# A change to a kernel

A Trainium2 kernel in raw Bass. Each change is traced through the code before it is run; then its result is given, and at the end why.

## The inputs

From the reference program:

~~~python
D_MODEL = 1024
BATCH = 1
SEQ = 512
DEPTH = 1
MLA_HEADS = 8
MLA_NOPE = 64
MLA_ROPE = 32
MLA_V = 64
MLA_QK = MLA_NOPE + MLA_ROPE
MLA_Q_RANK = 384
MLA_KV_RANK = 256
ROPE_THETA = 10000.0
NSA_HEADS = 8
NSA_KV_HEADS = 2
NSA_GROUP = NSA_HEADS // NSA_KV_HEADS
NSA_HEAD_DIM = 64
N_BRANCH = 3
CMP_BLOCK = 32
CMP_STRIDE = 16
CMP_HIDDEN = 128
SEL_BLOCK = 64
SEL_TOP_N = 16
WINDOW = 512
FORCE_SCORE = 1e4
REL_BUCKETS = 32
REL_MAX_DIST = 128
D_FF = 4 * D_MODEL
Q_BLOCK = 128
SEL_Q_BLOCK = 64
EPS = 1e-6
MLA_OUT = MLA_HEADS * MLA_V
NSA_OUT = NSA_HEADS * NSA_HEAD_DIM
MIX_WIDTH = MLA_OUT + NSA_OUT
IN_SPLIT_SIZES = (MLA_Q_RANK, MLA_KV_RANK, MLA_ROPE, NSA_HEADS * NSA_HEAD_DIM,
                  2 * N_BRANCH * NSA_KV_HEADS * NSA_HEAD_DIM, N_BRANCH * NSA_HEADS)
D_IN = sum(IN_SPLIT_SIZES)
kernel_name = "hymba_mla_nsa_hybrid_block"
_drawn_inputs = setup_inputs
def setup_inputs(seed: int = 0) -> dict:
    key = jax.random.key(seed)
    ks = jax.random.split(key, 21)
    L = DEPTH
    def nrm(k, shape, scale):
        return jax.random.normal(k, shape, jnp.float32) * scale
    def gain(k, shape):
        return 1.0 + 0.01 * jax.random.normal(k, shape, jnp.float32)
    return {
        "x": nrm(ks[0], (BATCH, SEQ, D_MODEL), 1.0),
        "ln1_g": gain(ks[1], (L, D_MODEL)),
        "w_in": nrm(ks[2], (L, D_MODEL, D_IN), D_MODEL ** -0.5),
        "mla_cq_norm_g": gain(ks[3], (L, MLA_Q_RANK)),
        "mla_ckv_norm_g": gain(ks[4], (L, MLA_KV_RANK)),
        "mla_w_uq": nrm(ks[5], (L, MLA_Q_RANK, MLA_HEADS * MLA_QK), MLA_Q_RANK ** -0.5),
        "mla_w_ukv": nrm(ks[6], (L, MLA_KV_RANK, MLA_HEADS * (MLA_NOPE + MLA_V)), MLA_KV_RANK ** -0.5),
        "mla_q_gain": gain(ks[7], (L, MLA_QK)),
        "mla_k_gain": gain(ks[8], (L, MLA_QK)),
        "nsa_q_gain": gain(ks[9], (L, NSA_HEAD_DIM)),
        "nsa_k_gain": gain(ks[10], (L, N_BRANCH, NSA_HEAD_DIM)),
        "nsa_cmp_pe": nrm(ks[11], (L, 2, CMP_BLOCK, NSA_HEAD_DIM), 0.1),
        "nsa_cmp_w1": nrm(ks[12], (L, 2, CMP_BLOCK * NSA_HEAD_DIM, CMP_HIDDEN), (CMP_BLOCK * NSA_HEAD_DIM) ** -0.5),
        "nsa_cmp_w2": nrm(ks[13], (L, 2, CMP_HIDDEN, NSA_HEAD_DIM), CMP_HIDDEN ** -0.5),
        "rel_bias": nrm(ks[14], (REL_BUCKETS, NSA_HEADS), 0.5),
        "grp_norm_mla": gain(ks[15], (L, MLA_OUT)),
        "grp_norm_nsa": gain(ks[16], (L, NSA_OUT)),
        "w_o": nrm(ks[17], (L, MIX_WIDTH, D_MODEL), MIX_WIDTH ** -0.5),
        "ln2_g": gain(ks[18], (L, D_MODEL)),
        "w_up": nrm(ks[19], (L, D_MODEL, D_FF), D_MODEL ** -0.5),
        "w_down": nrm(ks[20], (L, D_FF, D_MODEL), D_FF ** -0.5),
    }
def setup_inputs(seed=0):
    import zlib
    import numpy as np
    out = dict(_drawn_inputs(seed))
    spreads = {}
    factors = {'ln1_g': 4.749,
     'mla_cq_norm_g': 8.0,
     'mla_ckv_norm_g': 7.623,
     'mla_q_gain': 8.0,
     'mla_k_gain': 8.0,
     'nsa_q_gain': 8.0,
     'nsa_k_gain': 8.0,
     'grp_norm_mla': 8.0,
     'grp_norm_nsa': 8.0,
     'ln2_g': 7.643}
    for name, (base, spread) in spreads.items():
        noise = np.random.default_rng([zlib.crc32(name.encode()), seed]).standard_normal(out[name].shape)
        drawn = base * np.exp(spread * noise) if base else spread * noise
        out[name] = __import__('jax').numpy.asarray(drawn.astype(out[name].dtype))
    for name, factor in factors.items():
        out[name] = (out[name] * factor).astype(out[name].dtype)
    return out
~~~

## The kernel

This version passes the check below. Parts that the changes do not touch are left out, as marked.

~~~python
from contextlib import ExitStack
import concourse.bass as bass
import numpy as np
from concourse import mybir
F32 = mybir.dt.float32
F32R = mybir.dt.float32r
ALU = mybir.AluOpType
ACT = mybir.ActivationFunctionType
AX = mybir.AxisListType
P = 128
D_MODEL, SEQ, D_FF = 1024, 512, 4096
NT = SEQ // P
KD = D_MODEL // P
HEADS = 8
NOPE, ROPE, QK, VD = 64, 32, 96, 64
Q_RANK, KV_RANK = 384, 256
HD = 64
CMP_BLOCK, CMP_STRIDE, CMP_HIDDEN = 32, 16, 128
N_CMP = SEQ // CMP_STRIDE - 1
NC = 32
# ... lines 21 to 34 left out
def weight_pieces():
    out = []
    def add(what, count, width, split=True):
# ... lines 38 to 52 left out
PIECES = weight_pieces()
PIECE_AT = {(what, i): n for n, (what, i, _, _) in enumerate(PIECES)}
# ... lines 55 to 60 left out
VEC = NEAR + FAR
class Signal:
# ... lines 63 to 65 left out
    def mark(self, key=0):
        self.count += self.step
        self.known[self.name, key] = self.count
        return self.sem, self.step
    def at(self, key=0):
# ... lines 71 to 80 stand in the diff
ROW_END = [unit_of(r, 3) for r in range(len(ROWS))]
DENSE = [("cq", t) for t in range(NT)] + [("ckv", t) for t in range(NT)]
# ... lines 83 to 89 stand in the diff
def last_user(piece):
    what, i, _, _ = PIECES[piece]
# ... lines 92 to 105 stand in the diff
    if _what == "wo" and PIECES[_n][1] < RING:
        SPLIT_AT_UNIT.setdefault(N_MLA + 20 + 3 * PIECES[_n][1], []).append(_n)
    elif _g in (("nq", NT - 1), ("nkv", NT - 1)):
        SPLIT_AT_UNIT.setdefault(1 + unit_of(ROWS.index(_g), PIECES[SPLITS[_m]][1]), []).append(_n)
    elif _g in _early:
        SPLIT_AFTER.setdefault(DENSE[DENSE.index(_g) - 1], []).append(_n)
# ... lines 112 to 123 left out
def build(nc, a, out, known):
    with ExitStack() as ctx:
        base = (nc.sbuf_base + 63) // 64 * 64
        top = [base]
        def place(name, cols, dt=F32, at=None, parts=P):
            off = top[0] if at is None else at
            if at is None:
                top[0] += cols * 4
            assert off + cols * 4 <= nc.sbuf_usable_end, (name, off)
            return nc.alloc_sbuf_tensor_at(name, [parts, cols], dt, offset=off)[:, :]
# ... lines 134 to 141 left out
        act_hi = place("act_hi", KD * SEQ, F32R).rearrange("p (k s) -> p k s", k=KD)
        act_lo = place("act_lo", KD * SEQ, F32R).rearrange("p (k s) -> p k s", k=KD)
# ... lines 144 to 173 left out
        r_mk = r_mla + NT * HEADS * P * 4
        gain_c = place("gain_c", Q_RANK + KV_RANK, at=r_mk)
        onehot = place("onehot", VEC, at=r_mk + 2560, parts=33)
        bias_vec = place("bias_vec", VEC, at=r_mk + 2560 + VEC * 4, parts=8)
        c_hi = place("c_hi", 5 * SEQ, F32R, at=r_bias).rearrange("p (k s) -> p k s", k=5)
        c_lo = place("c_lo", 5 * SEQ, F32R, at=r_bias + 5 * SEQ * 4).rearrange("p (k s) -> p k s", k=5)
        ln_row = place("ln_row", 2 * D_MODEL, at=r_work).rearrange("p (b n) -> p b n", b=2)
        ln_sq = place("ln_sq", D_MODEL, at=r_work + 8192)
        qk_row = place("qk_row", 2 * HEADS * QK, at=r_work).rearrange("p (b n) -> p b n", b=2)
        qk_out = place("qk_out", HEADS * QK, at=r_work + 6144)
        qk_sq = place("qk_sq", HEADS * QK, at=r_work + 9216)
# ... lines 185 to 190 stand in the diff
        hid_k = place("hid_k", 2 * NC, at=r_mk + 15488)
        kc_row = place("kc_row", HD, at=r_mk + 15744, parts=64)
        kc_sq = place("kc_sq", HD, at=r_mk + 16000, parts=64)
        r_mv = r_mk + 16384
        gain_grp = place("gain_grp", D_MODEL, at=r_mv)
        gain_ln2 = place("gain_ln2", D_MODEL, at=r_mv + 4096)
        mix_row = place("mix_row", 2 * 512, at=r_mla + 8192).rearrange("p (b n) -> p b n", b=2)
        gate_t = place("gate_t", SEQ, at=r_mla + 13824, parts=24)
# ... lines 199 to 203 left out
        def const(name, parts=P):
            at, n = CONST_AT[name]
            return consts[0:parts, at:at + n]
# ... lines 207 to 219 left out
        ss_mix, rs_mix = stat(2 * NT), stat(2 * NT)
        pe_col, kc_ss, kc_rs = stat(2), stat(1), stat(1)
        banks = [psum(f"bank{i}") for i in range(8)]
        D, T, S, O = banks[0:2], banks[2:4], banks[4:6], banks[6:8]
        TD = T + D
# ... lines 225 to 232 left out
        dense_done, turned = signal("dense_done"), signal("turned")
        scores, half_scored, mixed = signal("scores"), signal("half_scored"), signal("mixed")
        squares, copied, turn_hi = signal("squares"), signal("copied"), signal("turn_hi")
        probs, relu_done, a_hi_done = signal("probs"), signal("relu_done"), signal("a_hi_done")
        act_pt, exp_small = signal("act_pt"), signal("exp_small")
        summed, scaled, turn_lo = signal("summed"), signal("scaled"), signal("turn_lo")
        lows, dve_pt, o_used = signal("lows"), signal("dve_pt"), signal("o_used")
        dve_step, x2_done, sq_done, a_lo_done = signal("dve_step"), signal("x2_done"), signal("sq_done"), signal("a_lo_done")
# ... lines 241 to 243 left out
        def bank_of(kind, key):
            return known.get(("bank", kind, key), 0)
# ... lines 246 to 250 left out
        def used_by(n):
            what, i, _, _ = PIECES[n]
            last = {"uq": Q_RANK // P, "ukv": KV_RANK // P}.get(what, 4)
# ... lines 254 to 282 left out
        def _(pool):
# ... lines 284 to 292 left out
            for name, tab in (("g_q", tab_q), ("g_k", tab_k)):
                g = const(name)
                for n, lo, hi in ((0, 0, NOPE), (NOPE, NOPE, QK), (QK, NOPE + 16, QK), (QK + 16, NOPE, NOPE + 16)):
                    w = hi - lo
                    gain = g[:, lo:hi].unsqueeze(1).to_broadcast([P, NT, w])
                    if n == 0:
                        ins = pool.tensor_scalar(tab[:, :, 0:w], gain, 1.0, 1.0, ALU.mult, ALU.mult)
                    else:
                        ins = pool.tensor_tensor(tab[:, :, n:n + w], gain, rope[:, :, n - NOPE:n - NOPE + w], ALU.mult)
# ... lines 302 to 317 left out
            for name, tab in (("uq", tab_q), ("ukv", tab_k)):
                for t in range(NT):
# ... lines 320 to 322 left out
                    if name == "ukv":
                        pool.tensor_scalar(ss, ss, ss_kr[:, t:t + 1], 1.0, ALU.add, ALU.mult).then_inc(*pool_step.mark(("kr", t)))
# ... lines 325 to 330 left out
                    for lo, src in ((0, NOPE + 16), (16, NOPE)):
                        sin = tab[:, t, QK + lo:QK + lo + 16].unsqueeze(1).to_broadcast([P, HEADS, 16])
                        ins = pool.tensor_tensor(tmp[:, :, lo:lo + 16], row[:, :, src:src + 16], sin, ALU.mult)
                    ins.then_inc(*pool_step.mark(("rot", name, t)))
                    pool.wait_ge(*pool_step.at(("rot", name, t)))
                    pool.wait_ge(*dve_step.at(("gain", name, t)))
                    pool.tensor_tensor(fin[:, :, NOPE:QK], fin[:, :, NOPE:QK], tmp, ALU.add).then_inc(*roped.mark((name, t)))
            pool.wait_ge(*vec_out.at())
            pool.wait_ge(*dense_done.at(("ukv", NT - 1, 1)))
            pool.dma_start(bias, bass.AP(vec_dram.tensor, 0, [[1, P], [VEC, HEADS], [1, SEQ]])).then_inc(*bias_in.mark())
# ... lines 341 to 346 left out
            pool.wait_ge(*mixed.at(N_MLA - 1))
            for h in range(HEADS):
                pool.dma_start(bias_ct[32 * (h % 4):32 * (h % 4) + 32, h // 4, :],
                               bass.AP(vec_dram.tensor, h * VEC + NEAR, [[CMP_STRIDE, NC], [1, SEQ]])
                               ).then_inc(*biasc_in.mark(h))
            pool.dma_start(gain_grp, a["gain_grp"]).then_inc(*gaing_in.mark())
            pool.dma_start(gain_ln2, a["gain_ln2"]).then_inc(*gain2_in.mark())
            for t in range(NT):
                pool.wait_ge(*squares.at(("mix", 0, t)))
# ... lines 356 to 362 stand in the diff
                pool.wait_ge(*squares.at(("ln2", t)))
                rsqrt(("ln2", t), rs_ln[:, t:t + 1], ss_ln[:, t:t + 1], D_MODEL)
        @block.scalar
        def _(act):
            act.dma_start(gain_ln1, a["gain_ln1"]).then_inc(*gain1_in.mark())
# ... lines 368 to 375 left out
            def after(group):
                for n in SPLIT_AFTER.get(group, ()):
                    split_hi(n)
            def to_hi(key, dst, cols, width):
                act.wait_ge(*turned.at(key))
                src = TD[bank_of("T", key)][:, 0:cols * width].rearrange("p (k s) -> p k s", k=cols)
                if key[0] == "mix":
                    src = backwards(src)
                act.activation(dst, src, ACT.Copy).then_inc(*turn_hi.mark(key))
            for t in range(NT):
                act.wait_ge(*x_in[t].at())
                if t:
                    act.wait_ge(*squares.at(("ln1", t - 1)))
                act.activation(ln_sq, x[:, t, :], ACT.Square, accum_out=ss_ln[:, t:t + 1]).then_inc(*squares.mark(("ln1", t)))
# ... lines 390 to 396 left out
            for t in range(NT):
                key = ("cq", t)
                act.wait_ge(*dense_done.at(key))
# ... lines 400 to 416 left out
            def turned_out(name, t, half):
                key = (name, t, half)
                act.wait_ge(*turned.at(key))
                src = TD[bank_of("T", key)][0:QK, :].rearrange("p (h s) -> p h s", h=4)
                if name == "uq":
                    src = backwards(src)
                dst = m_q[0:QK, t, 4 * half:4 * half + 4, :] if name == "uq" else m_k[0:QK, 4 * half:4 * half + 4, t * P:(t + 1) * P]
# ... lines 424 to 474 left out
            def row_in(key):
                b, t = key
                act.wait_ge(*dense_done.at(key))
# ... lines 478 to 490 left out
                if b == "nq":
                    act.activation(square, bank, ACT.Square).then_inc(*squares.mark(key))
                    act.activation(raw_row[:, j, :], bank, ACT.Copy).then_inc(*copied.mark(key))
                else:
                    src = bank.rearrange("p (b v n) -> p b v n", b=2, v=2)
                    two_b = lambda r: r[:, 0:256].rearrange("p (b n) -> p b n", b=2)
                    act.activation(two_b(square), src[:, :, 0, :], ACT.Square).then_inc(*squares.mark(key))
                    act.activation(n_v[:, t, :, :], src[:, :, 1, :], ACT.Copy).then_inc(*copied.mark(("nv", t)))
                    act.activation(two_b(raw_row[:, j, :]), src[:, :, 0, :], ACT.Copy).then_inc(*copied.mark(key))
# ... lines 500 to 504 left out
            for n in range(N_MLA):
                unit_step(n, N_MLA)
                if n - 1 in ROW_END:
                    row_in(ROWS[ROW_END.index(n - 1)])
                for m in SPLIT_AT_UNIT.get(n, ()):
                    split_hi(m)
            def top_taps(t):
# ... lines 512 to 524 stand in the diff
                    pt_out(n - 3)
                if n - 1 < N_MLA:
                    exp_unit(n - 1)
                if n == N_MLA:
                    row_in(ROWS[-1])
            last = len(UNITS)
            for n in range(N_MLA, last + 3):
                if n - 3 >= N_MLA and (n - 3) % 2 == 0:
                    pt_out(n - 3)
                if n - 1 >= N_MLA and n - 1 < last:
                    exp_unit(n - 1)
                u = n - N_MLA
                if 1 <= u < 1 + NT:
                    top_taps(u - 1)
# ... lines 539 to 552 stand in the diff
                done = n - 10
                if done >= N_MLA and UNITS[done][0] == "cmp":
                    t = UNITS[done][1]
# ... lines 556 to 565 stand in the diff
                if t:
                    act.wait_ge(*squares.at(("ln2", t - 1)))
                act.activation(ln_sq, x[:, t, :], ACT.Square, accum_out=ss_ln[:, t:t + 1]).then_inc(*squares.mark(("ln2", t)))
                after(("wo", 1, t))
                if t:
                    for half in range(2):
                        to_hi(("ln2", t - 1, half), act_hi[:, 4 * half:4 * half + 4, (t - 1) * P:t * P], 4, P)
            for half in range(2):
                to_hi(("ln2", NT - 1, half), act_hi[:, 4 * half:4 * half + 4, (NT - 1) * P:], 4, P)
            for half in range(2):
                for f in range(UP_HALF):
                    key = ("up", half, f)
                    act.wait_ge(*dense_done.at(key))
# ... lines 579 to 588 left out
        def _(dve):
# ... lines 590 to 594 left out
            def after(group):
                for n in SPLIT_AFTER.get(group, ()):
                    split_lo(n)
            def to_lo(key, dst, hi, cols):
                dve.wait_ge(*turn_hi.at(key))
                src = TD[bank_of("T", key)][:, 0:cols * P].rearrange("p (k s) -> p k s", k=cols)
                if key[0] == "mix":
                    src = backwards(src)
                dve.tensor_tensor(dst, src, hi.bitcast(F32), ALU.subtract).then_inc(*turn_lo.mark(key))
            def ln_rows(t, name, gain):
                dve.wait_ge(*rsqrt_done.at((name, t)))
                if t >= 2:
                    dve.wait_ge(*turned.at((name, t - 2, 1)))
                dve.scalar_tensor_tensor(ln_row[:, t % 2, :], x[:, t, :], rs_ln[:, t:t + 1], gain, ALU.mult, ALU.mult).then_inc(*scaled.mark((name, t)))
            def ln_lows(t, name):
                for half in range(2):
                    to_lo((name, t, half), act_lo[:, 4 * half:4 * half + 4, t * P:(t + 1) * P],
                          act_hi[:, 4 * half:4 * half + 4, t * P:(t + 1) * P], 4)
# ... lines 613 to 624 left out
            for j in range(4):
                lo, hi = 512 * j, min(512 * (j + 1), VEC)
                dve.wait_ge(*turned.at(("vec", j)))
                dve.tensor_copy(bias_vec[:, lo:hi], TD[bank_of("T", ("vec", j))][0:8, 0:hi - lo]).then_inc(*dve_step.mark(f"vec{j}"))
            def latent_row(name, t):
                lo, hi, c = (0, Q_RANK, t) if name == "cq" else (Q_RANK, Q_RANK + KV_RANK, NT + t)
# ... lines 631 to 674 left out
            def low_unit(n):
# ... lines 676 to 681 left out
                if kind == "cmp":
# ... lines 683 to 685 left out
                    dve.tensor_tensor(s.rearrange("p (g n) -> p g n", g=2), bank[:, 0:256].rearrange("p (g n) -> p g n", g=2),
                                      bias_c[:, t, :, :], ALU.add).then_inc(*dve_step.mark(("c0", t)))
# ... lines 688 to 698 left out
            def pt_out(n):
                kind, t, h = UNITS[n]
                nk = 2 * P if kind == "cmp" else (t + 1) * P
                dve.wait_ge(*turned.at(("p", n)))
                if n >= 2:
                    dve.wait_ge(*mixed.at(n - 2))
                dve.tensor_copy(pt_buf[:, n % 2, 0:nk], TD[bank_of("T", ("p", n))][:, 0:nk]).then_inc(*dve_pt.mark(n))
            def out_row(kind, t):
# ... lines 707 to 717 left out
                if kind != "mla":
                    j = ("cmp", "sel", "win").index(kind)
                    dve.tensor_tensor(r, r, gates[:, t, 8 * j:8 * j + 8], ALU.mult).then_inc(*dve_step.mark(("d3", kind, t)))
                    dve.wait_ge(*dve_step.at(("d3", kind, t)))
                rb = r.unsqueeze(2).to_broadcast([P, HEADS, HD])
                dve.wait_ge(*mixed.at(n))
# ... lines 724 to 731 stand in the diff
                    dve.tensor_tensor(tmp.rearrange("p (h n) -> p h n", h=HEADS), bank, rb, ALU.mult).then_inc(*dve_step.mark(("o", kind, t)))
                    dve.wait_ge(*dve_step.at(("o", kind, t)))
                    dve.tensor_tensor(o_nsa[:, t % 2, :], o_nsa[:, t % 2, :], tmp, ALU.add).then_inc(*o_used.mark((kind, t)))
            def nsa_sum(key):
                b, t = key
                n = 8 if b == "nq" else 4
                dve.wait_ge(*squares.at(key))
                dve.tensor_reduce(ss_row[:, 8 * (t % 2):8 * (t % 2) + n], square[:, 0:n * HD].rearrange("p (h n) -> p h n", h=n),
                                  AX.X, ALU.add).then_inc(*summed.mark(key))
            def nsa_row(key):
# ... lines 742 to 748 left out
                dve.tensor_tensor(row, row, rs.unsqueeze(2).to_broadcast([P, n, HD]), ALU.mult).then_inc(*dve_step.mark(("nr", key)))
                dve.wait_ge(*dve_step.at(("nr", key)))
                before = (b, t - 2) if t >= 2 else ("nq", NT - 2 + t) if b == "nkv" else None
                if before:
                    dve.wait_ge(*turned.at(before))
# ... lines 754 to 762 left out
            def nsa_turned(key):
                b, t = key
                k = 4 if b == "nq" else 2
                dve.wait_ge(*turned.at(key))
                dst = (n_q if b == "nq" else n_k)[:, :, t * P:(t + 1) * P]
                src = TD[bank_of("T", key)][:, 0:k * P].rearrange("p (k s) -> p k s", k=k)
                dve.tensor_copy(dst, backwards(src) if b == "nq" else src).then_inc(*dve_step.mark(("turned", key)))
            def gate_row(t):
                dve.wait_ge(*copied.at(("cmp", t)))
                g = gates[:, t, :]
                dve.tensor_scalar(g, g, 1.0, None, ALU.add).then_inc(*dve_step.mark(("g0", t)))
# ... lines 774 to 794 left out
            for n in range(N_MLA, N_MLA + 3):
                if (n - 3) % 2 == 1:
                    pt_out(n - 3)
            gate_row(NT - 1)
            out_row("mla", NT - 1)
            def low_taps(t):
                bank = TD[bank_of("T", ("taps", t))][:, 0:2 * P].rearrange("p (j s) -> p j s", j=2)
# ... lines 802 to 817 stand in the diff
                to_lo(("mix", g, t), act_lo[at], act_hi[at], 4)
            def compress(u):
                if 2 <= u < 2 + NT:
                    low_taps(u - 2)
                if u == 5:
                    dve.wait_ge(*turned.at("gt"))
                    dve.tensor_copy(gate_t.rearrange("p (t s) -> p t s", t=NT),
                                    backwards(TD[bank_of("T", "gt")][0:24, :].rearrange("p (t s) -> p t s", t=NT))).then_inc(*dve_step.mark("gt"))
                if u == 7:
                    dve.wait_ge(*turned.at("gates"))
                    dve.tensor_copy(gates, TD[bank_of("T", "gates")][:, 0:NT * 24].rearrange("p (t n) -> p t n", t=NT)).then_inc(*dve_step.mark("gates"))
                    dve.memset(v_diag, 0.0).then_inc(*dve_step.mark("vd0"))
                    dve.memset(hid_v, 0.0).then_inc(*dve_step.mark("hv0"))
                    dve.memset(hid_k, 0.0).then_inc(*dve_step.mark("hk0"))
                if u in (8, 9):
# ... lines 833 to 843 stand in the diff
                    kv = (u - 16) // 4
                    dve.wait_ge(*exp_small.at(kv))
                    e = z_buf[:, 1, kv, :]
                    dve.tensor_scalar(e, e, 1.0, None, ALU.add).then_inc(*dve_step.mark(("e1", kv)))
                    dve.wait_ge(*dve_step.at(("e1", kv)))
                    dve.reciprocal(z_buf[:, 2, kv, :], e).then_inc(*dve_step.mark(("e2", kv)))
                    dve.wait_ge(*dve_step.at(("e2", kv)))
                    z = z_buf[:, 0, kv, :].rearrange("p (g c) -> p g c", g=2)
                    r = z_buf[:, 2, kv, :].rearrange("p (g c) -> p g c", g=2)
                    if kv == 0:
                        dve.tensor_tensor(hid_k.rearrange("p (g c) -> p g c", g=2)[:, :, 0:N_CMP], z, r, ALU.mult).then_inc(*dve_step.mark("hid_k"))
                    else:
                        for g in range(2):
                            rep = lambda v: v[:, g, :].unsqueeze(1).to_broadcast([P, 4, N_CMP])
                            dve.tensor_tensor(hid_v[:, g, :, 0:N_CMP], rep(z), rep(r), ALU.mult).then_inc(*dve_step.mark(("hid_v", g)))
# ... lines 859 to 864 left out
                if u == 22:
                    dve.wait_ge(*turned.at("kc"))
                    bank = TD[bank_of("T", "kc")]
                    dve.tensor_copy(kc_row, bank[0:64, 0:HD]).then_inc(*dve_step.mark("kc0"))
# ... lines 869 to 871 left out
                    dve.tensor_reduce(kc_ss[0:64, :], kc_sq, AX.X, ALU.add).then_inc(*dve_step.mark("kc_ss"))
                if u == 23:
                    dve.wait_ge(*turned.at("vc"))
                    bank = TD[bank_of("T", "vc")]
                    for h in range(4):
                        ps = slice(32 * h, 32 * h + 32)
                        dve.tensor_copy(v_diag[ps, :, HD * h:HD * h + HD], bank[ps, 0:2 * HD].rearrange("p (g n) -> p g n", g=2)).then_inc(*dve_step.mark(("vd", h)))
                if u == 25:
                    dve.wait_ge(*rsqrt_done.at("kc"))
                    dve.scalar_tensor_tensor(kc_sq, kc_row, kc_rs[0:64, :], const("g_nk", 64)[:, 0:HD], ALU.mult, ALU.mult).then_inc(*dve_step.mark("kc2"))
                if u == 27:
                    dve.wait_ge(*turned.at("kcT"))
# ... lines 884 to 886 left out
            last = len(UNITS)
            dve.wait_ge(*bias_in.at())
            for n in range(N_MLA, last + 5):
# ... lines 890 to 894 left out
                if n - 1 >= N_MLA and n - 1 < last and UNITS[n - 1][0] == "cmp":
                    t, m = UNITS[n - 1][1], out_of(n - 1)
                    dve.wait_ge(*probs.at(n - 1))
                    dve.tensor_reduce(den[:, 8 * (m % 4):8 * (m % 4) + 8], p_buf[:, (n - 1) % 2, 0:256].rearrange("p (h c) -> p h c", h=HEADS),
                                      AX.X, ALU.add).then_inc(*dve_step.mark(("den", t)))
                for m in SPLIT_AT_UNIT.get(n, ()):
                    split_lo(m)
                done = n - 5
                if done >= N_MLA and done < last:
                    kind, t, h = UNITS[done]
                    if kind == "cmp" or h == HEADS - 1:
                        out_row(kind, t)
                done = n - 8
                if done >= N_MLA and done < last and UNITS[done][0] == "cmp":
                    mix_rows(1, UNITS[done][1])
# ... lines 910 to 929 stand in the diff
            for half in range(2):
                for f in range(UP_HALF):
                    dve.wait_ge(*relu_done.at((half, f)))
                    if f >= 2 or half:
                        dve.wait_ge(*a_lo_done.at((half, f - 2) if f >= 2 else (0, UP_HALF - 2 + f)))
                    dve.tensor_tensor(sq_b[:, f % 2, :], relu_b[:, f % 2, :], relu_b[:, f % 2, :], ALU.mult).then_inc(*sq_done.mark((half, f)))
                    after(("up", half, f))
                    dve.wait_ge(*a_hi_done.at((half, f)))
                    dve.tensor_tensor(a_lo[:, f, :], sq_b[:, f % 2, :], a_hi[:, f, :].bitcast(F32), ALU.subtract).then_inc(*a_lo_done.mark((half, f)))
                for c in range(2):
                    for i in range(UP_HALF // 2):
                        after(("down", half, c, i))
                    for t in range(NT):
                        dve.wait_ge(*mixed.at(("down", half, c, t)))
                        xs = x[:, t, 512 * c:512 * c + 512]
                        if half:
                            dve.wait_ge(*x2_done.at(("part", c, t)))
                        done = y_done.mark((t, c)) if half else x2_done.mark(("part", c, t))
                        dve.tensor_tensor(xs, down_banks(half, c)[t], xs, ALU.add).then_inc(*done)
        @block.tensor
        def _(pe):
            bank_users = {"D": [], "T": []}
            def take(kind, key, freed_by):
                users = bank_users[kind]
                if len(users) >= 2:
                    sig, k = users[-2]
                    pe.wait_ge(*sig.at(k))
                known["bank", kind, key] = len(users) % 2
                users.append((sig_key := freed_by))
                return (D if kind == "D" else T)[(len(users) - 1) % 2]
            def three(dst, act_cols, n, w_cols, start, stop):
                a_h, a_l = act_cols
                w_h, w_l = w_cols
                pe.matmul(dst, a_h, w_h, start=start, stop=False)
                pe.matmul(dst, a_h, w_l, start=False, stop=False)
                return pe.matmul(dst, a_l, w_h, start=False, stop=stop)
            def piece(what, i):
                n = PIECE_AT[what, i]
                pe.wait_ge(*lo_done.at(n))
                m = SPLIT_AT[n] % RING
                return w_hi[:, m, :], w_lo[:, m, :]
            def used(ins, what, i):
                ins.then_inc(*piece_used.mark(PIECE_AT[what, i]))
            def turn(key, tiles, freed_by, kind="T", step=P):
                bank = take(kind, key, freed_by)
                if kind == "D":
                    known["bank", "T", key] = 2 + known["bank", "D", key]
                for i, tile in enumerate(tiles):
                    k, m = tile.shape
                    ins = pe.transpose(bank[0:m, i * step:i * step + k], tile, ident[0:k, 0:k])
                ins.then_inc(*turned.mark(key))
            def turn_ln(name, t):
                pe.wait_ge(*scaled.at((name, t)))
                for half in range(2):
                    turn((name, t, half), [ln_row[:, t % 2, (4 * half + k) * P:(4 * half + k + 1) * P] for k in range(4)],
                         (turn_lo, (name, t, half)))
            def project(block_, t, pieces=range(4)):
# ... lines 987 to 990 left out
                dst = D[known["bank", "D", key]][:, 0:n]
                if block_ == "cq":
                    pe.wait_ge(*turn_lo.at(("ln1", t, 1)))
                for i in pieces:
                    h, l = piece(block_, i)
                    for j in range(2):
                        k = 2 * i + j
                        ins = three(dst, (act_hi[:, k, t * P:(t + 1) * P], act_lo[:, k, t * P:(t + 1) * P]), n,
# ... lines 999 to 1048 left out
            def score_unit(n):
# ... lines 1050 to 1054 left out
                if kind == "mla":
                    ins = pe.matmul(bank[:, 0:nk], m_q[0:QK, t, h, :], m_k[0:QK, h, 0:nk], start=True, stop=True)
                elif kind == "cmp":
                    for h in range(HEADS):
# ... lines 1059 to 1062 left out
                        ins = pe.matmul(bank[:, NC * h:NC * h + NC], n_q[ps, h % 4, t * P:(t + 1) * P], k_cmp[ps, :], start=True, stop=True)
                else:
                    ps = slice(64 * (h // 4), 64 * (h // 4) + 64)
                    ins = pe.matmul(bank[:, 0:nk], n_q[ps, h % 4, t * P:(t + 1) * P], n_k[ps, int(kind == "win"), 0:nk], start=True, stop=True)
# ... lines 1067 to 1072 left out
            def mix_unit(n):
# ... lines 1074 to 1077 left out
                if m >= 2 and (h == 0 or kind == "cmp"):
                    k2, t2 = OUTS[m - 2]
                    pe.wait_ge(*(o_used.at((k2, t2)) if k2 in ("mla", "sel") else dve_step.at(("o", k2, t2))))
                if kind == "cmp":
                    for g in range(2):
                        ins = pe.matmul(bank[:, 256 * g:256 * g + 256], pt_buf[:, n % 2, g * P:(g + 1) * P], v_diag[:, g, :], start=True, stop=True)
                else:
                    for j in range(t + 1):
                        v = m_v[:, j, h * VD:(h + 1) * VD] if kind == "mla" else \
                            n_v[:, j, int(kind == "win"), HD * (h // 4):HD * (h // 4) + HD]
                        ins = pe.matmul(bank[:, 64 * h:64 * h + 64], pt_buf[:, n % 2, j * P:(j + 1) * P], v, start=j == 0, stop=j == t)
                ins.then_inc(*mixed.mark(n))
# ... lines 1090 to 1093 left out
            for half in range(2):
                pe.wait_ge(*copied.at(("turned", ("ukv", NT - 1, half))))
            for n in range(N_MLA + 4):
# ... lines 1097 to 1106 left out
                if n - 4 in ROW_END[0:8]:
                    turn_nsa(ROWS[ROW_END.index(n - 4)])
            def turn_taps(t):
                turn(("taps", t), [raw_cmp[:, t, j * P:(j + 1) * P] for j in range(2)], (dve_step, ("taps", t, 1)), kind="D")
            def hidden(kv, quarter):
                if quarter == 0:
# ... lines 1113 to 1135 stand in the diff
                    pe.wait_ge(*copied.at(("cmp", NT - 1)))
                if u < NT:
                    turn_taps(u)
                if u == 4:
                    pe.wait_ge(*dve_step.at(("g1", NT - 1)))
                    turn("gt", [gates[:, t, :] for t in range(NT)], (dve_step, "gt"), kind="D")
                if u == 6:
                    pe.wait_ge(*dve_step.at("gt"))
                    turn("gates", [gate_t[:, t * P:(t + 1) * P] for t in range(NT)], (dve_step, "gates"), kind="D", step=24)
                if u in (7, 8):
# ... lines 1146 to 1155 stand in the diff
                    pe.matmul(bank[0:64, 0:HD], hid_k, const("w2")[:, 0:HD], start=True, stop=True).then_inc(*turned.mark("kc"))
                if u == 22:
                    pe.wait_ge(*dve_step.at(("hid_v", 1)))
                    bank = take("T", "vc", (dve_step, ("vd", 3)))
                    for g in range(2):
                        ins = pe.matmul(bank[:, g * HD:(g + 1) * HD], hid_v[:, g, :, :].rearrange("p h c -> p (h c)"), const("w2")[:, HD:], start=True, stop=True)
                    ins.then_inc(*turned.mark("vc"))
                if 19 <= u < 19 + NT:
                    turn_mix(0, u - 19)
                if u == 26:
                    pe.wait_ge(*dve_step.at("kc2"))
                    turn("kcT", [kc_sq], (dve_step, "k_cmp"))
            last = len(UNITS)
# ... lines 1169 to 1175 stand in the diff
                if n - 2 >= N_MLA and n - 2 < last:
                    turn_unit(n - 2)
                if n - 4 >= N_MLA and n - 4 < last:
# ... lines 1179 to 1201 stand in the diff
            for half in range(2):
                for f in range(UP_HALF):
                    if f >= 4:
                        pe.wait_ge(*relu_done.at((half, f - 4)))
                    elif half:
                        pe.wait_ge(*x2_done.at(("part", 0, f)))
                    dst = up_bank(half, f)
                    h, l = piece(("up", half), f)
                    for k in range(KD):
# ... lines 1211 to 1213 left out
                        ins = pe.matmul(dst, l[:, ws], act_hi[:, k, :], start=False, stop=k == KD - 1)
                    ins.then_inc(*dense_done.mark(("up", half, f)))
                for c in range(2):
                    for i in range(UP_HALF // 2):
                        h, l = piece(("down", half, c), i)
                        for t in range(NT):
                            dst = down_banks(half, c)[t]
                            if i == 0 and (half or c):
                                if c == 1:
                                    pe.wait_ge(*relu_done.at((half, UP_HALF - 4 + t)))
                                else:
                                    pe.wait_ge(*x2_done.at(("part", 1, t)))
                            for j in range(2):
# ... lines 1227 to 1229 left out
                                ins = three(dst, (a_hi[:, f, t * P:(t + 1) * P], a_lo[:, f, t * P:(t + 1) * P]), 512,
                                            (h[:, j * 512:(j + 1) * 512], l[:, j * 512:(j + 1) * 512]), f == 0, f == UP_HALF - 1)
                            if i == UP_HALF // 2 - 1:
                                ins.then_inc(*mixed.mark(("down", half, c, t)))
# ... lines 1234 to 1254 left out
    return np.eye(P, dtype=np.float32), mask, rope.reshape(P, -1), onehot
# ... lines 1256 to 1295 left out
        ins = {k: nc.dram_tensor(k, x.shape, mybir.dt.from_np(x.dtype), kind="ExternalInput").ap() for k, x in arrays.items()}
# ... lines 1297 to 1300 left out
~~~

## The check

Each version is built for the chip and then run in the instruction-level simulator with its race detector on. The run must end, and the outputs must be finite and agree with the reference within bounds. A version can fail by a data race, a semaphore race, a deadlock, NaN or inf, wrong values, a read of memory that it has not written, or a refusal by the build. The simulator fills memory that was never written with NaN and refuses most reads of bytes that still belong to an earlier tile.

## Change 1, to the kernel above

~~~diff
--- before.py
+++ after.py
@@ -71,10 +71,11 @@
         return self.sem, self.known.get((self.name, key), self.step)
 UNITS = [("mla", t, h) for t in range(NT) for h in range(HEADS)]
 N_MLA = len(UNITS)
-for _t in range(NT):
+for _t in reversed(range(NT)):
     UNITS += [(b, _t, h) for b in ("sel", "win") for h in range(HEADS)]
-    UNITS += {0: [], 1: [("cmp", 0, 0), ("cmp", 1, 0)]}.get(_t, [("cmp", _t, 0)])
+    UNITS += {NT - 1: [], NT - 2: [("cmp", NT - 1, 0), ("cmp", NT - 2, 0)]}.get(_t, [("cmp", _t, 0)])
 OUTS = list(dict.fromkeys(u[0:2] for u in UNITS))
+MIXES = [(0, t) for t in range(NT)] + [(1, t) for t in reversed(range(NT))]
 ROWS = [(b, t) for b in ("nq", "nkv", "cmp") for t in range(NT)]
 def unit_of(row, piece_):
     return 2 * (4 * row + piece_) // 3
@@ -83,7 +84,8 @@
 DENSE += [("uq", t, c) for t in range(NT) for c in range(2)]
 DENSE += [("ukv", t, c) for t in range(NT) for c in range(2)]
 DENSE += [("nq", t) for t in range(NT)] + [("nkv", t) for t in range(NT)] + [("cmp", t) for t in range(NT)]
-DENSE += [("wo", c, t) for c in range(2) for t in range(NT)]
+WO = [(0, t) for t in reversed(range(NT))] + [(1, t) for t in range(NT)]
+DENSE += [("wo", c, t) for c, t in WO]
 for _h in range(2):
     DENSE += [("up", _h, f) for f in range(UP_HALF)]
     DENSE += [("down", _h, c, i) for c in range(2) for i in range(UP_HALF // 2)]
@@ -92,14 +94,14 @@
     if what in ("uq", "ukv"):
         return (what, NT - 1, 1)
     if what == "wo":
-        return ("wo", i // 4, NT - 1)
+        return ("wo", i // 4, 0 if i < 4 else NT - 1)
     if what[0] == "up":
         return (*what, i)
     if what[0] == "down":
         return (*what, i)
     return (what, NT - 1)
 SPLIT_AFTER, SPLIT_AT_UNIT = {}, {}
-_early = (("cq", NT - 1), ("ckv", NT - 1), ("uq", NT - 1, 1), ("ukv", NT - 1, 1), ("wo", 0, NT - 1))
+_early = (("cq", NT - 1), ("ckv", NT - 1), ("uq", NT - 1, 1), ("ukv", NT - 1, 1), ("wo", 0, 0))
 for _m, _n in enumerate(SPLITS[RING:]):
     _g = last_user(SPLITS[_m])
     _what = PIECES[_n][0]
@@ -185,6 +187,7 @@
         rope_t = place("rope_t", HEADS * ROPE, at=r_temp)
         taps = place("taps", 4 * SEQ, at=r_mk).rearrange("p (j s) -> p j s", j=4)
         bias_ct = place("bias_ct", 2 * SEQ, at=r_mk + 8192).rearrange("p (g s) -> p g s", g=2)
+        tap_planes = place("tap_planes", 6 * SEQ, at=r_mk).rearrange("p (j s) -> p j s", j=6)
         v_diag = place("v_diag", 2 * 256, at=r_mk + 12288).rearrange("p (g n) -> p g n", g=2)
         hid_v = place("hid_v", 2 * P, at=r_mk + 14336).rearrange("p (g h c) -> p g h c", g=2, h=4)
         k_cmp = place("k_cmp", NC, at=r_mk + 15360)
@@ -356,7 +359,7 @@
                 rsqrt(("mix", 0, t), rs_mix[:, t:t + 1], ss_mix[:, t:t + 1], 512)
             pool.wait_ge(*dve_step.at("kc_ss"))
             rsqrt("kc", kc_rs[0:64, :], kc_ss[0:64, :], HD)
-            for t in range(NT):
+            for t in reversed(range(NT)):
                 pool.wait_ge(*squares.at(("mix", 1, t)))
                 rsqrt(("mix", 1, t), rs_mix[:, NT + t:NT + t + 1], ss_mix[:, NT + t:NT + t + 1], 512)
             for t in range(NT):
@@ -512,13 +515,13 @@
                 act.wait_ge(*turned.at(("taps", t)))
                 bank = TD[bank_of("T", ("taps", t))][:, 0:2 * P].rearrange("p (j s) -> p j s", j=2)
                 for i in range(2):
-                    act.activation(taps[0:HD, i:4:2, t * P:(t + 1) * P], bank[HD * i:HD * i + HD, :, :],
+                    act.activation(tap_planes[0:HD, 2 * i:2 * i + 2, t * P:(t + 1) * P], bank[HD * i:HD * i + HD, :, :],
                                    ACT.Copy).then_inc(*copied.mark(("taps", t, i)))
             def mix_square(g, t):
                 src = o_mla[:, t, :] if g == 0 else o_nsa[:, t % 2, :]
-                i = g * NT + t - 1
-                if i >= 0:
-                    act.wait_ge(*squares.at(("mix", i // NT, i % NT)))
+                i = MIXES.index((g, t))
+                if i:
+                    act.wait_ge(*squares.at(("mix", *MIXES[i - 1])))
                 act.activation(square, src, ACT.Square, accum_out=ss_mix[:, g * NT + t:g * NT + t + 1]).then_inc(*squares.mark(("mix", g, t)))
             for n in range(N_MLA, N_MLA + 3):
                 if (n - 3) % 2 == 0:
@@ -539,14 +542,14 @@
                 if 6 <= u < 6 + NT:
                     act.wait_ge(*o_used.at(("mla", u - 6)))
                     mix_square(0, u - 6)
-                if u in (14, 18):
-                    kv = (u - 14) // 4
+                if u in (15, 19):
+                    kv = (u - 15) // 4
                     act.wait_ge(*dve_step.at(("z", kv)))
                     act.activation(z_buf[:, 1, kv, :], z_buf[:, 0, kv, :], ACT.Exp, scale=-1.0).then_inc(*exp_small.mark(kv))
                 if 20 <= u < 20 + NT:
                     to_hi(("mix", 0, u - 20), act_hi[:, 0:4, (u - 20) * P:(u - 19) * P], 4, P)
                 done = n - 5
-                if done >= N_MLA and (done < last) and UNITS[done][0] == "cmp" and UNITS[done][1] < NT - 1:
+                if done >= N_MLA and (done < last) and UNITS[done][0] == "cmp" and UNITS[done][1] > 0:
                     t = UNITS[done][1]
                     act.wait_ge(*o_used.at(("cmp", t)))
                     mix_square(1, t)
@@ -556,10 +559,10 @@
                     to_hi(("mix", 1, t), act_hi[:, 4:8, t * P:(t + 1) * P], 4, P)
                 for m in SPLIT_AT_UNIT.get(n, ()):
                     split_hi(m)
-            act.wait_ge(*o_used.at(("cmp", NT - 1)))
-            mix_square(1, NT - 1)
-            to_hi(("mix", 1, NT - 1), act_hi[:, 4:8, (NT - 1) * P:], 4, P)
-            for t in range(NT):
+            act.wait_ge(*o_used.at(("cmp", 0)))
+            mix_square(1, 0)
+            to_hi(("mix", 1, 0), act_hi[:, 4:8, 0:P], 4, P)
+            for t in reversed(range(NT)):
                 after(("wo", 0, t))
             for t in range(NT):
                 act.wait_ge(*x2_done.at((1, t)))
@@ -724,8 +727,8 @@
                 if kind == "mla":
                     dve.tensor_tensor(o_mla[:, t, :].rearrange("p (h n) -> p h n", h=HEADS), bank, rb, ALU.mult).then_inc(*o_used.mark((kind, t)))
                 elif kind == "sel":
-                    if t >= 2:
-                        dve.wait_ge(*dve_step.at(("mixrow", 1, t - 2)))
+                    if t < 2:
+                        dve.wait_ge(*dve_step.at(("mixrow", 1, t + 2)))
                     dve.tensor_tensor(o_nsa[:, t % 2, :].rearrange("p (h n) -> p h n", h=HEADS), bank, rb, ALU.mult).then_inc(*o_used.mark((kind, t)))
                 else:
                     tmp = raw_row[:, m % 2, :]
@@ -802,16 +805,15 @@
                 lo = int(t == 0)
                 for i in range(2):
                     dve.wait_ge(*copied.at(("taps", t, i)))
-                    dve.tensor_copy(taps[HD:P, i:4:2, t * P - 1 + lo:(t + 1) * P - 1],
+                    dve.tensor_copy(tap_planes[HD:P, 2 * i:2 * i + 2, t * P - 1 + lo:(t + 1) * P - 1],
                                     bank[HD * i:HD * i + HD, :, lo:]).then_inc(*dve_step.mark(("taps", t, i)))
             def mix_rows(g, t):
                 dve.wait_ge(*rsqrt_done.at(("mix", g, t)))
-                if g or t:
-                    i = g * NT + t - 2
-                    if i >= 0:
-                        dve.wait_ge(*turned.at(("mix", i // NT, i % NT)))
+                i = MIXES.index((g, t))
+                if i >= 2:
+                    dve.wait_ge(*turned.at(("mix", *MIXES[i - 2])))
                 src = o_mla[:, t, :] if g == 0 else o_nsa[:, t % 2, :]
-                dve.scalar_tensor_tensor(mix_row[:, (g * NT + t) % 2, :], src, rs_mix[:, g * NT + t:g * NT + t + 1],
+                dve.scalar_tensor_tensor(mix_row[:, i % 2, :], src, rs_mix[:, g * NT + t:g * NT + t + 1],
                                          gain_grp[:, 512 * g:512 * g + 512], ALU.mult, ALU.mult).then_inc(*dve_step.mark(("mixrow", g, t)))
             def mix_lows(g, t):
                 at = (slice(None), slice(4 * g, 4 * g + 4), slice(t * P, (t + 1) * P))
@@ -833,11 +835,14 @@
                     g = u - 8
                     dve.wait_ge(*turned.at(("bc", g)))
                     dve.tensor_copy(bias_c[:, :, g, :], TD[bank_of("T", ("bc", g))].rearrange("p (t n) -> p t n", t=NT)).then_inc(*dve_step.mark(("bc", g)))
-                if u in (13, 17):
-                    kv = (u - 13) // 4
+                if u == 9:
+                    dve.wait_ge(*turned.at(("bc", 1)))
+                    dve.tensor_copy(tap_planes[:, 4:6, 0:CMP_BLOCK:2], const("pe").rearrange("p (kv l) -> p kv l", kv=2)).then_inc(*dve_step.mark("pe_rows"))
+                if u in (14, 18):
+                    kv = (u - 14) // 4
                     dve.wait_ge(*turned.at(("hid", kv)))
                     bank = TD[bank_of("T", ("hid", kv))]
-                    dve.tensor_copy(pe_col[:, kv:kv + 1], bank[:, 64:65]).then_inc(*dve_step.mark(("pe", kv)))
+                    dve.tensor_copy(pe_col[:, kv:kv + 1], bank[:, 2 * N_CMP:2 * N_CMP + 1]).then_inc(*dve_step.mark(("pe", kv)))
                     dve.wait_ge(*dve_step.at(("pe", kv)))
                     dve.tensor_scalar(z_buf[:, 0, kv, :], bank[:, 0:2 * N_CMP], pe_col[:, kv:kv + 1], None, ALU.add).then_inc(*dve_step.mark(("z", kv)))
                 if u in (16, 20):
@@ -910,20 +915,19 @@
                 done = n - 11
                 if done >= N_MLA and done < last and UNITS[done][0] == "cmp":
                     mix_lows(1, UNITS[done][1])
-            mix_rows(1, NT - 1)
-            mix_lows(1, NT - 1)
+            mix_rows(1, 0)
+            mix_lows(1, 0)
             dve.wait_ge(*gain2_in.at())
-            for c in range(2):
-                for t in range(NT):
-                    key = ("wo", c, t)
-                    dve.wait_ge(*dense_done.at(key))
-                    xs = x[:, t, 512 * c:512 * c + 512]
-                    dve.tensor_tensor(xs, D[bank_of("D", key)], xs, ALU.add).then_inc(*x2_done.mark((c, t)))
-                    after(key)
-                    if c and t:
-                        ln_rows(t - 1, "ln2", gain_ln2)
-                    if c and t >= 2:
-                        ln_lows(t - 2, "ln2")
+            for c, t in WO:
+                key = ("wo", c, t)
+                dve.wait_ge(*dense_done.at(key))
+                xs = x[:, t, 512 * c:512 * c + 512]
+                dve.tensor_tensor(xs, D[bank_of("D", key)], xs, ALU.add).then_inc(*x2_done.mark((c, t)))
+                after(key)
+                if c and t:
+                    ln_rows(t - 1, "ln2", gain_ln2)
+                if c and t >= 2:
+                    ln_lows(t - 2, "ln2")
             ln_rows(NT - 1, "ln2", gain_ln2)
             ln_lows(NT - 2, "ln2")
             ln_lows(NT - 1, "ln2")
@@ -1113,23 +1117,20 @@
                     take("D", ("hid", kv), (dve_step, ("z", kv)))
                     known["bank", "T", ("hid", kv)] = 2 + known["bank", "D", ("hid", kv)]
                 bank = TD[known["bank", "T", ("hid", kv)]]
-                n = PIECE_AT["w1", 2 * kv + quarter % 2]
+                n = PIECE_AT["w1", 2 * kv + quarter // 2]
                 pe.wait_ge(*raw_in[n % RAW].at(n))
-                for i in range(8):
-                    lp = 8 * (quarter % 2) + i
+                for i in range(4 * (quarter % 2), 4 * (quarter % 2) + 4):
+                    lp = 8 * (quarter // 2) + i
                     w = raw[:, n % RAW, i * P:(i + 1) * P]
-                    if quarter < 2:
-                        tok = taps[:, 2 * kv:2 * kv + 2, 2 * lp:2 * lp + CMP_STRIDE * (N_CMP - 1) + 1:CMP_STRIDE]
-                        ins = pe.matmul(bank[:, 0:2 * N_CMP], w, tok, start=lp == 0, stop=lp == 15)
-                    else:
-                        ins = pe.matmul(bank[:, 64:65], w, const("pe")[:, 16 * kv + lp:16 * kv + lp + 1], start=lp == 0, stop=lp == 15)
-                if quarter == 2:
+                    tok = tap_planes[:, kv:6:2, 2 * lp:2 * lp + CMP_STRIDE * (N_CMP - 1) + 1:CMP_STRIDE]
+                    ins = pe.matmul(bank[:, 0:3 * N_CMP], w, tok, start=lp == 0, stop=lp == 15)
+                if quarter == 1:
                     ins.then_inc(*taps_used.mark(n))
                 if quarter == 3:
                     ins.then_inc(*turned.mark(("hid", kv)))
             def turn_mix(g, t):
                 pe.wait_ge(*dve_step.at(("mixrow", g, t)))
-                turn(("mix", g, t), [mix_row[:, (g * NT + t) % 2, k * P:(k + 1) * P] for k in range(4)],
+                turn(("mix", g, t), [mix_row[:, MIXES.index((g, t)) % 2, k * P:(k + 1) * P] for k in range(4)],
                      (turn_lo, ("mix", g, t)), kind="D")
             def compress(u):
                 if u == 0:
@@ -1146,10 +1147,10 @@
                     g = u - 7
                     pe.wait_ge(*biasc_in.at(HEADS - 1))
                     turn(("bc", g), [bias_ct[:, g, t * P:(t + 1) * P] for t in reversed(range(NT))], (dve_step, ("bc", g)), kind="D")
-                if u == 9:
-                    pe.wait_ge(*dve_step.at(("taps", NT - 1, 1)))
-                if 9 <= u < 17:
-                    hidden((u - 9) // 4, (u - 9) % 4)
+                if u == 10:
+                    pe.wait_ge(*dve_step.at("pe_rows"))
+                if 10 <= u < 18:
+                    hidden((u - 10) // 4, (u - 10) % 4)
                 if u == 21:
                     pe.wait_ge(*dve_step.at("hid_k"))
                     bank = take("T", "kc", (dve_step, "kc0"))
@@ -1169,7 +1170,7 @@
             pe.wait_ge(*dve_step.at(("turned", ROWS[7])))
             for n in range(N_MLA, last + 10):
                 if n < last:
-                    if UNITS[n] == ("cmp", 0, 0):
+                    if UNITS[n] == ("cmp", NT - 1, 0):
                         pe.wait_ge(*dve_step.at("k_cmp"))
                     score_unit(n)
                 compress(n - N_MLA)
@@ -1179,23 +1180,22 @@
                     mix_unit(n - 4)
                 if n - 9 >= N_MLA and n - 9 < last and UNITS[n - 9][0] == "cmp":
                     turn_mix(1, UNITS[n - 9][1])
-            for c in range(2):
-                for t in range(NT):
-                    dst = take("D", ("wo", c, t), (x2_done, (c, t)))
-                    if c == 0:
-                        pe.wait_ge(*turn_lo.at(("mix", 1, t)))
-                        pe.wait_ge(*turn_lo.at(("mix", 0, t)))
-                    for i in range(4):
-                        h, l = piece("wo", 4 * c + i)
-                        for j in range(2):
-                            k = 2 * i + j
-                            ins = three(dst, (act_hi[:, k, t * P:(t + 1) * P], act_lo[:, k, t * P:(t + 1) * P]), 512,
-                                        (h[:, j * 512:(j + 1) * 512], l[:, j * 512:(j + 1) * 512]), k == 0, k == KD - 1)
-                        if i < 3 and t == NT - 1:
-                            used(ins, "wo", 4 * c + i)
-                    ins.then_inc(*dense_done.mark(("wo", c, t)))
-                    if c and t:
-                        turn_ln("ln2", t - 1)
+            for c, t in WO:
+                dst = take("D", ("wo", c, t), (x2_done, (c, t)))
+                if c == 0:
+                    pe.wait_ge(*turn_lo.at(("mix", 1, t)))
+                    pe.wait_ge(*turn_lo.at(("mix", 0, t)))
+                for i in range(4):
+                    h, l = piece("wo", 4 * c + i)
+                    for j in range(2):
+                        k = 2 * i + j
+                        ins = three(dst, (act_hi[:, k, t * P:(t + 1) * P], act_lo[:, k, t * P:(t + 1) * P]), 512,
+                                    (h[:, j * 512:(j + 1) * 512], l[:, j * 512:(j + 1) * 512]), k == 0, k == KD - 1)
+                    if i < 3 and ("wo", c, t) == last_user(PIECE_AT["wo", 4 * c]):
+                        used(ins, "wo", 4 * c + i)
+                ins.then_inc(*dense_done.mark(("wo", c, t)))
+                if c and t:
+                    turn_ln("ln2", t - 1)
             turn_ln("ln2", NT - 1)
             for t in range(NT):
                 pe.wait_ge(*turn_lo.at(("ln2", t, 1)))
~~~

### Trace

1. The diff, hunk by hunk.
- `UNITS` runs NSA tiles t = 3, 2, 1, 0; cmp units follow; `MIXES` lists mix order.
- `WO` becomes (0,3),(0,2),(0,1),(0,0),(1,0)..(1,3); `DENSE`, `last_user` and `_early` follow it.
- `tap_planes`: 6 planes at `r_mk`, 12288 bytes.
- Pool: `rsqrt` for mix 1 in reverse.
- ACT: tap copies go to planes 2i..2i+1; `mix_square` waits by `MIXES`; Exp moves to u 15/19; the tail mix tile is 0; `after` loop reversed.
- DVE: `sel` wait uses t+2; tap copies; `mix_rows` slot by `MIXES`; new `pe_rows`; z step at u 14/18, column 62; tail and `WO` loop.
- PE: `hidden` regrouped to N = 93 and moved to u 10..17; `turn_mix` slot; k_cmp wait on ("cmp",3,0); `WO` loop.

2. Unit positions. The old list has 16 units, then 16 plus cmp 0 and cmp 1. The new list has sel3/win3 at u 0..15, sel2/win2 at 16..31, cmp3 at 32, cmp2 at 33, sel1/win1 at 34..49, cmp1 at 50, sel0/win0 at 51..66, cmp0 at 67. The kinds stand at the old positions; only t changes. `OUTS` therefore keeps its kinds by index, and the O-bank wait on `OUTS[m - 2]` follows the list.

3. Does sel3 at u = 0 read rows not yet there? It needs `n_q` tile 3, `n_k` tiles 0..3 and later `n_v` 0..3. PE waits `dve_step.at(("turned", ROWS[7]))` before the loop, and ROWS[7] is ("nkv",3). DVE's semaphore is cumulative over its queue, which the Trainium skill's PSUM page calls strict FIFO for VectorE, so earlier turned copies are covered. ACT issues the `n_v` copy before the nkv `raw_row` copy, with both on `copied`, so `n_v` is covered as well. DVE waits `bias_in` before its loop. The inner scoring lines are left out; they take t from the unit.

4. `o_nsa[:, t % 2, :]`. sel3 uses slot 1 and sel2 slot 0. sel1 is written at u = 41+5 = 46 and waits `("mixrow", 1, 3)`, issued at u = 32+8 = 40. sel0 is written at u = 58+5 = 63 and waits mixrow(1,2), issued at 41. Both waits point backwards. The ACT square of the old slot precedes its rsqrt, which precedes mixrow. The overwrite is ordered.

5. Mix pipeline. (1,3) has i = 4, slot 0, and waits turned (0,2), also slot 0. (1,2) has i = 5, slot 1, and waits (0,3). (1,0) has i = 7 and waits (1,2). PE reads `MIXES.index((g, t)) % 2`, the same slot. ACT squares run 0..3 for g 0, then 3, 2, 1 in the loop and 0 after it. Is cmp1 caught by ACT? cmp1 is `last - 18`, so n-5 and n-10 both fall below `last + 3`. cmp0 at `last - 1` needs `last + 4`, outside the loop, hence the tail call. Pool's reversed order matches. DVE's out_row for cmp0 falls at n = last + 4, inside its range; `mix_rows(1, 0)` and `mix_lows(1, 0)` follow. PE's `turn_mix(1,0)` falls at last + 8, below last + 10.

6. Tap layout. PSUM tile j is kv and the partition half i is the group. The old plane was 2*kv + g; the new plane is 2*g + kv. `kv:6:2` picks planes kv, kv+2, kv+4: group 0, group 1, and pe for that kv. `pe_rows` writes planes 4:6, even columns 0..30, in shape [128,2,16] from the (kv l) constant; the old reader's index `16 * kv + lp` agrees. Step lp reads third-plane column 2*lp at c = 0, exactly pe element lp. Product column 2*31 = 62 holds the pe sum, and DVE reads `2 * N_CMP`.

7. Third-plane columns for c = 1..30: are these bytes unwritten? Planes 4 and 5 are bytes 8192..12288 of `r_mk`, exactly `bias_ct`. The eight DMAs fill 4 x 32 partitions, two g planes and 512 columns, so every byte is written. The products land in columns 63..92, which `bank[:, 0:2 * N_CMP]` and column 62 leave unread. An overflow there would need a mask value near the fp32 limit; the vector's values are left out. The highest column read is 30 + 480 = 510; the upper half is written up to 510 and the lower half up to 511.

8. Does `pe_rows` race with users of `bias_ct`? PE waits `biasc_in.at(HEADS - 1)`, the full total of all eight DMAs, then transposes bc 0 and 1 at u 7 and 8. DVE waits `turned.at(("bc", 1))` before the write, so the DMA writes and the reads of both g planes are ordered before it. PE waits `pe_rows` at u = 10. The removed tap wait is covered: tap steps precede `pe_rows` on `dve_step`, and DVE had waited ACT's `copied` for each tap. `v_diag` begins at 12288, so its u = 7 memset does not overlap.

9. `hidden` loop. Quarter 0: piece 2kv, i 0..3, lp 0..3. Quarter 1: i 4..7, lp 4..7, then `taps_used` on piece 2kv at its last read. Quarter 2: piece 2kv+1, i 0..3, lp 8..11. Quarter 3: lp 12..15, stop, turned. One group of 93 fp32 columns fits a bank, and start occurs only at lp 0. Does a D take split the group? D takes are hid0 at u 10, hid1 at 14 and mix at 19; each hid has its own bank. Scores, P turns and outputs use S, T and O. mix(0,0) waits z0 and mix(0,1) at u 20 waits z1, issued at DVE u 18.

10. Timing cycles. hid0 ends at PE u 13, z0 is DVE u 14, Exp is ACT u 15, and its reader is DVE u 16. hid1: 17, 18, 19, 20. PE reads `hid_k` at 21 and `hid_v` at 22. Each wait names an earlier trip; no cycle shows.

11. `WO`. Piece release at c = 0 occurs at (0,0), matching `last_user`; at c = 1 it occurs at (1,3). Early splits hang on `DENSE` before ("wo",0,0), namely (0,1). DVE then waits for (0,0) matmuls, which need `x2_done` of (0,2), already issued: no deadlock. ACT's `after` goes 3, 2, 1, 0, the same split order as DVE. The banks: wo(0,3) waits turn_lo(mix,1,1) and wo(0,2) waits turn_lo(mix,1,0), both issued by DVE before its `WO` loop. `used_by` has lines left out, but it is keyed by piece.

12. ln2. ACT squares x tile t after `x2_done.at((1, t))`; (0,t) was added earlier in DVE order. `to_hi` for ln2 tile t-1 overwrites `act_hi` only after turned, which PE issues after wo(1,t), after all reads of tile t-1. The skill has MATMULs completing in program order. This is ordered.

13. Weighing. No fault was met. The riskiest new access is `pe_rows` writing over `bias_ct`; `dve.wait_ge(*turned.at(("bc", 1)))` closes its front and PE's wait on `pe_rows` closes its back. The remaining doubt is the size of stale bias values in the unread columns and the omitted lines of the split machinery. The forecast is a pass.

Verdict before the run: it passes the check (chance of passing: 86 in 100).

### Result

The version read memory that it had not written, or went out of bounds.

~~~text
RuntimeError: Attempt to read data for sbuf tensor tap_planes_91 (id: 48) accessed memory that's potentially conflicting with
  - bias_ct_90 (line 135, 
~~~

## Trying a fix

The message, cut after "line 135,", refuses a read of `tap_planes_91` because bytes it touches still belong to `bias_ct_90`. `bias_ct` covers bytes 8192 to 12288 from `r_mk`, which are planes 4 and 5 of `tap_planes`. The write marked "pe_rows" takes over only the even columns 0 to 30 there. `hidden` reads `kv:6:2` at columns 2*lp + 16*c, c = 0..30, so already lp = 0 reads column 32, last written through `bias_ct`. Step 7 counted those bytes as written, but under another tile. The change's third-plane read set this off. Every third-plane column read must be written through `tap_planes` first. Filling both planes with zero after `turned.at(("bc", 1))` keeps the 93-column matmuls; planes 0 to 3 are covered by the tap copies.

~~~diff
--- before.py
+++ after.py
@@ -838,4 +838,6 @@
                 if u == 9:
                     dve.wait_ge(*turned.at(("bc", 1)))
+                    dve.memset(tap_planes[:, 4:6, :], 0.0).then_inc(*dve_step.mark("pe_zero"))
+                    dve.wait_ge(*dve_step.at("pe_zero"))
                     dve.tensor_copy(tap_planes[:, 4:6, 0:CMP_BLOCK:2], const("pe").rearrange("p (kv l) -> p kv l", kv=2)).then_inc(*dve_step.mark("pe_rows"))
                 if u in (14, 18):
~~~

The memset writes all 512 columns of both planes on 128 partitions, behind the last transposes of `bias_ct`. The wait on "pe_zero" orders the overlapping copy, and PE still waits for "pe_rows". No space is added, and `dve_step` gains one marked increment. Columns 63 to 92 become finite and remain unread. The remaining risk is a fault in the reversed order or in the left-out piece release that the refused read hid; the printed waits show none, so a pass is likely. Chance of passing: 87 in 100.

The patched version passed the check.

The run confirms that filling planes 4 and 5 through `tap_planes` ends the refusal; the patched version was not run on a chip. The patch only quiets the check: it changes the filler behind product columns 63 to 92, which nothing reads, and leaves the used results as they were. It keeps the 93-column matmuls, at the cost of one more DVE memset and wait before "pe_rows". A fill of the even columns up to 510 would also cover the reads. "planes 0 to 3 are covered" holds for the columns read: the upper half's column 511 is not written.

## Why change 1 failed

The rule is the check's own, not a skill page's: for most reads, bytes have to be written through the tensor that reads them. Before the change the pe matmuls read `const("pe")`, and of the tensors at `r_mk` the tap matmuls read only `taps` and the ("bc", g) transposes only `bias_ct`, which its own DMAs had filled. On the printed code a chip reads bias bytes, ordered by semaphores, into product columns that nobody uses; no chip run shows this.

On a chip. Only the checker objects to this; by the code and the pages no harm to the result on a chip follows (not run).

The trace in hindsight. Step 7 went wrong. It asked "are these bytes unwritten?" and closed on "so every byte is written". That settles NaN only. The check also refuses bytes that "still belong to an earlier tile". Step 7 had itself noted that planes 4 and 5 are exactly `bias_ct`; comparing the columns that `pe_rows` writes with those read would have shown the wrong owner.

Step 8 argued the order of the accesses, which does not change ownership. Step 13 then took the overwrite as the riskiest access, when the risk lay in the bytes that `pe_rows` does not overwrite, and weighed their size instead of their owner.

Step 1's "cmp units follow" is loose; step 2 gives the interleaved positions correctly. Step 6's arithmetic holds.

To carry over. When a tensor is placed over bytes that another tensor has written, this check wants, for most reads, each byte read through it to have been written through that same tensor since, filler included; some ordered write at that address is not enough for it.
